# A change to a kernel

A Trainium2 kernel in raw Bass. Each change is traced through the code before it is run; then its result is given, and at the end why.

## The inputs

From the reference program:

~~~python
D_MODEL = 1024
BATCH = 1
SEQ = 256
DEPTH = 2
CTX_LEN = 256
GRID_W = 64
N_HEADS = 8
HEAD_DIM = 64
ATT_W = N_HEADS * HEAD_DIM
WIN_ROWS = 8
WIN_COLS = 16
HY_W = 512
HY_ORDER = 2
HY_SHORT = 3
HY_EMB = 33
HY_BANDS = (HY_EMB - 1) // 2
HY_FILT = 64
HY_DECAY_TARGET = 1e-2
HY_FAST_PCT = 0.3
HY_SLOW_PCT = 1.5
HY_MAX_DECAY = math.log(HY_DECAY_TARGET) / HY_FAST_PCT
HY_MIN_DECAY = math.log(HY_DECAY_TARGET) / HY_SLOW_PCT
HY_DECAY_SHIFT = 0.05
PROJ_W = 3 * ATT_W + 3 * HY_W + 2 * D_MODEL
D_FF = 2816
N_EXPERTS = 8
TOP_K = 2
N_DENSE = (DEPTH + 1) // 2
N_MOE = DEPTH // 2
N_MOD = 6
EPS = 1e-6
kernel_name = "hybrid_na_hyena_moe_dit_block"
_drawn_inputs = setup_inputs
def setup_inputs(seed: int = 0) -> dict:
    key = jax.random.key(seed)
    ks = jax.random.split(key, 32)
    f32 = jnp.float32
    def nrm(k, shape, s):
        return s * jax.random.normal(k, shape, f32)
    D = D_MODEL
    return {
        'x': nrm(ks[0], (BATCH, SEQ, D), 1.0),
        'c': nrm(ks[1], (BATCH, D), 1.0),
        'ctx': nrm(ks[2], (BATCH, CTX_LEN, D), 1.0),
        'c_ctx': nrm(ks[3], (D,), 1.0),
        'w_mod': nrm(ks[4], (DEPTH, D, N_MOD * D), 0.5 * D ** -0.5),
        'b_mod': nrm(ks[5], (DEPTH, N_MOD * D), 0.02),
        'norm1_g': 1.0 + nrm(ks[6], (DEPTH, D), 0.02),
        'norm2_g': 1.0 + nrm(ks[7], (DEPTH, D), 0.02),
        'w_in': nrm(ks[8], (DEPTH, D, PROJ_W), D ** -0.5),
        'rpb': nrm(ks[9], (DEPTH, N_HEADS, 2 * WIN_ROWS - 1, 2 * WIN_COLS - 1), 0.1),
        'hy_conv_w': nrm(ks[10], (DEPTH, HY_SHORT, 3 * HY_W), HY_SHORT ** -0.5),
        'hy_conv_b': nrm(ks[11], (DEPTH, 3 * HY_W), 0.02),
        'hy_w1': nrm(ks[12], (DEPTH, HY_EMB, HY_FILT), HY_EMB ** -0.5),
        'hy_b1': nrm(ks[13], (DEPTH, HY_FILT), 0.1),
        'hy_w2': nrm(ks[14], (DEPTH, HY_FILT, HY_FILT), HY_FILT ** -0.5),
        'hy_b2': nrm(ks[15], (DEPTH, HY_FILT), 0.1),
        'hy_w3': nrm(ks[16], (DEPTH, HY_FILT, HY_ORDER * HY_W), 0.05 * HY_FILT ** -0.5),
        'hy_freq': 1.0 + nrm(ks[17], (DEPTH, 2, HY_FILT), 0.02),
        'hy_bias': nrm(ks[18], (DEPTH, HY_ORDER, HY_W), 0.5),
        'w_pa': nrm(ks[19], (DEPTH, ATT_W, D), ATT_W ** -0.5),
        'w_pb': nrm(ks[20], (DEPTH, HY_W, D), HY_W ** -0.5),
        'w_o': nrm(ks[21], (DEPTH, D, D), D ** -0.5),
        'ffn_w1': nrm(ks[22], (N_DENSE, D, D_FF), D ** -0.5),
        'ffn_w3': nrm(ks[23], (N_DENSE, D, D_FF), D ** -0.5),
        'ffn_w2': nrm(ks[24], (N_DENSE, D_FF, D), D_FF ** -0.5),
        'moe_router': nrm(ks[25], (N_MOE, D, N_EXPERTS), D ** -0.5),
        'moe_w1': nrm(ks[26], (N_MOE, N_EXPERTS, D, D_FF), D ** -0.5),
        'moe_w3': nrm(ks[27], (N_MOE, N_EXPERTS, D, D_FF), D ** -0.5),
        'moe_w2': nrm(ks[28], (N_MOE, N_EXPERTS, D_FF, D), D_FF ** -0.5),
        'final_g': 1.0 + nrm(ks[29], (D,), 0.02),
    }
def setup_inputs(seed=0):
    import zlib
    import numpy as np
    out = dict(_drawn_inputs(seed))
    spreads = {}
    factors = {'norm1_g': 6.966,
     'norm2_g': 15.917,
     'rpb': 48.185,
     'hy_conv_b': 8.0,
     'hy_b1': 3.435,
     'hy_b2': 2.899,
     'hy_freq': 8.0,
     'final_g': 8.87}
    for name, (base, spread) in spreads.items():
        noise = np.random.default_rng([zlib.crc32(name.encode()), seed]).standard_normal(out[name].shape)
        drawn = base * np.exp(spread * noise) if base else spread * noise
        out[name] = __import__('jax').numpy.asarray(drawn.astype(out[name].dtype))
    for name, factor in factors.items():
        out[name] = (out[name] * factor).astype(out[name].dtype)
    return out
~~~

## The kernel

This version passes the check below. Parts that the changes do not touch are left out, as marked.

~~~python
import math
from contextlib import ExitStack
import numpy as np
import concourse.bass as bass
from concourse import mybir
F32 = mybir.dt.float32
R32 = mybir.dt.float32r
U32 = mybir.dt.uint32
ALU = mybir.AluOpType
ACT = mybir.ActivationFunctionType
AX = mybir.AxisListType.X
P = 128
D = 1024
DK = D // P
L = 256
TOK = 2 * L
PROJ = 5120
ATT_W, HY_W = 512, 512
OFF_U, OFF_GA, OFF_GB = 1536, 3072, 4096
HEADS, HD = 8, 64
GRID, WIN = 64, 16
RPB_R, RPB_C = 15, 31
FF = 2816
FK = FF // P
NE = 8
BLK = 256
NB = FF // BLK
NFFT = 384
BINS = 128
HALF = 64
EPS = 1e-6
SCALE = HD ** -0.5
NEG = -1e30
MAGIC = 1.5 * 2.0 ** 23
TWO_PI_PARTS = (6.28125, 0.0019350051879882812, 3.0199157663446036e-07)
PI_CLIP = 3.1415925
HTB = (1, 2, 3, 0)
SMALL = (("cc", 2 * DK), ("ident", P), ("b_mod", 96), ("norm1_g", 2 * DK), ("norm2_g", 2 * DK),
         ("final_g", DK), ("hy_conv_w", 72), ("hy_conv_b", 24), ("hy_bias", 16), ("moe_router", DK * 8))
SMALL_AT = {name: sum(c for _, c in SMALL[:i]) for i, (name, _) in enumerate(SMALL)}
N_SMALL = sum(c for _, c in SMALL)
POS_AT, FW1_AT, FW2_AT, FB_AT, N_MLP = 0, 256, 384, 448, 452
MOD_U, U_U, QKV_U, MERGE_U, WO_U, UP_U, DOWN_U = 24, 6, 6, 16, 4, 22, 16
MRING = 4
MCH = 48
# ... lines 46 to 51 stand in the diff
CAP, GRP = 96, 32
ROUNDS = 3
FF_W = (256, 256, 192)
UNIT_KB = 8
SLOTS_KB = (48, 56, 64, 72, 80, 88, 96, 108, 116, 163, 171, 0, 8, 16)
EARLY_SLOTS = 11
RING = len(SLOTS_KB)
GATHERS = ((0, 1), (2, 3, 4), (5, 6, 7))
GATHER_STEPS = (4, 8, 8)
GATHER_AT = {es[0]: i_ for i_, es in enumerate(GATHERS)}
GATHER_OF = {e_: i_ for i_, es in enumerate(GATHERS) for e_ in es}
SEQ = []
for e_ in range(8):
    SEQ += [(e_, "up1", 0), (e_, "up3", 0)] + [(e_ - 1, "down", 2)] * (e_ > 0)
    SEQ += [(e_, "up1", 1), (e_, "up3", 1), (e_, "down", 0), (e_, "up1", 2), (e_, "up3", 2), (e_, "down", 1)]
SEQ.append((7, "down", 2))
def units_of(kind, r):
    return 3 if kind == "down" and r == 2 else 4
FIRST = {s_: sum(units_of(*q_[1:]) for q_ in SEQ[:i_]) for i_, s_ in enumerate(SEQ)}
N_EXPERT_UNITS = sum(units_of(*q_[1:]) for q_ in SEQ)
def unit_bases():
    base, n = [{}, {}], 0
    for l in range(2):
        stages = [("u", U_U), ("qkv", QKV_U), ("merge", MERGE_U), ("wo", WO_U)]
        if l == 0:
            stages += [("up", UP_U), ("down", DOWN_U)]
        for name, count in stages:
            base[l][name] = n
            n += count
    return base, n
def build(nc, t, out):
    base, n_units = unit_bases()
    top = ExitStack()
    with top:
        def sem(name):
            return top.enter_context(nc.semaphore(name))
        def sb(stack, name, shape, dt=F32):
            return stack.enter_context(nc.sbuf_tensor(name, shape, dt))
        X = sb(top, "x_residual", [P, DK, TOK])
        small = sb(top, "small_inputs", [P, N_SMALL])
        def part_of(name, spec=None, **sizes):
            a = SMALL_AT[name]
            ap = small[:, a:a + dict(SMALL)[name]]
            return ap.rearrange(spec, **sizes) if spec else ap
        cvec = part_of("cc", "p (k s) -> p k s", s=2)
        ident = part_of("ident")
        bmod = part_of("b_mod")
        g1 = part_of("norm1_g", "p (l k) -> p l k", l=2)
        g2 = part_of("norm2_g", "p (l k) -> p l k", l=2)
        gf = part_of("final_g")
        cw = part_of("hy_conv_w", "p (l j m) -> p l j m", l=2, j=3)
        cb = part_of("hy_conv_b", "p (l m) -> p l m", l=2)
        hyb = part_of("hy_bias", "p (l o c) -> p l o c", l=2, o=2)
        router = part_of("moe_router", "p (k e) -> p k e", k=DK)
        ones = sb(top, "ones", [P, P])
        eps = sb(top, "eps", [P, 1])
        unused = sb(top, "unused", [P, 1])
        svec = sb(top, "svec", [P, DK, P // MRING])
        mod = sb(top, "modulation", [P, 2 * MCH, 2])
        na1 = sb(top, "norm1_scale", [P, DK, 2])
        na2 = sb(top, "norm2_scale", [P, DK, 2])
        rs = sb(top, "rms", [P, TOK])
        mrow = rs[:, 0:BLK]
        sq = sb(top, "squares", [P, 2, TOK])
        act1 = sb(top, "filter_act", [P, L])
        PS = top.enter_context(nc.psum_tensor("psum", [P, 8, 512], F32))
        st = ExitStack()
        raw = sb(st, "raw_units", [P, 2, 2048])
        WH = sb(st, "units_hi", [P, 2, 2048], R32)
        WL = sb(st, "units_lo", [P, 2, 2048], R32)
        m1 = ExitStack()
        mring = sb(m1, "mod_units", [P, MRING, 2048])
# ... lines 124 to 146 left out
        taps = place("filter_taps", 67, [P, 2, 2, HY_W])
# ... lines 148 to 233 left out
        md_row, md_tr, md_out = sem("md_row"), sem("md_turn"), sem("md_out")
# ... lines 235 to 265 left out
        def mslot(l, i, n):
            if (l, i) == (1, MTRIPS - 1):
# ... lines 268 to 286 left out
        pooled = [0, 6, 6, 6, 0, 0]
        adds_before = [sum(c - 1 for c in pooled[:q] if c) for q in range(6)]
# ... lines 289 to 305 left out
        def mod_rows_out(l, i):
            return PS[:, 6 if (l, i) == (1, MTRIPS - 1) else MODB, 0:BLK]
        def mod_turn_out(l, i):
            return PS[:, 6, BLK:2 * BLK] if (l, i) == (1, MTRIPS - 1) else PS[:, MTB, 0:BLK]
# ... lines 310 to 315 left out
        def _(sp):
# ... lines 317 to 328 left out
            for l in range(2):
# ... lines 330 to 350 left out
                else:
                    with sp.Fori(0, U_U // 2) as i:
                        for s in range(2):
                            free(b["u"] + 2 * i + s)
                            sp.wait_ge(n_pe, 8 * 2 + pooled[2])
# ... lines 356 to 375 left out
                    with sp.Fori(0, NB) as i:
                        for s, w in enumerate(("ffn_w1", "ffn_w3")):
                            free(b["up"] + 2 * i + s)
                            load(0, s, raw[:, s, :], unit(t[w], i))
                    def down_loads(i):
                        for s in range(2):
                            free(b["down"] + 2 * i + s)
                            load(0, s, raw[:, s, 0:11 * P], unit(t["ffn_w2"], 2 * i + s))
                    with sp.Fori(0, DK) as i:
                        down_loads(i)
            sp.wait_ge(unit_done, base[1]["wo"])
            sp.wait_ge(m_lo, 8)
            for n in range(MRING):
                sp.dma_start(mslot(1, MTRIPS - 1, n), t["w_mod"][1][MOD_U - MRING + n]).then_inc(m2_in[n], 16)
            def experts(g):
                for e, kind, r in SEQ:
                    for u in range(units_of(kind, r)):
                        n = unit_at(g, e, kind, r) + u
                        if n >= RING:
                            sp.wait_ge(e_use, n - RING + 1)
                        elif n == LATE_MOD_SLOT:
                            sp.wait_ge(md_pe, 2 * MOD_U)
                        elif n == EARLY_SLOTS:
                            sp.wait_ge(lo_done, n_units)
                            sp.wait_ge(unit_done, n_units)
                        if kind == "down":
                            into, src = ering[n % RING][:], t["moe_w2"][e, 4 * r + u]
                        elif r < 2:
                            into, src = ering[n % RING][:], t["moe_" + kind][e, 4 * r + u]
                        else:
                            into, src = ering[n % RING][:, 0:8 * FF_W[2]], t["moe_" + kind + "_rest"][e, u]
                        sp.dma_start(into, src).then_inc(e_in[n % RING], 16)
            experts(0)
            sp.wait_ge(flag_ready, 1)
            with sp.If(sp.value_load(overi[0:1, 0:1], min_val=0, max_val=1) == 1):
                experts(1)
                experts(2)
            for i in range(4):
                sp.wait_ge(o_ready, 2 * i + 2)
                sp.dma_start(out[2 * i * P:(2 * i + 2) * P].rearrange("(k p) t -> p k t", p=P),
                             X[:, 2 * i:2 * i + 2, L:TOK]).then_inc(out_done, 16)
            sp.wait_ge(out_done, 64)
        @block.gpsimd
        def _(pool):
            def load(dst, src, s):
                pool.dma_start(dst, src).then_inc(s, 16)
            load(small[:], t["small"], consts_in)
            def dft_loads():
                load(dftf[:], t["dftf"], dft_in)
                load(dfti[:], t["dfti"], dft_in)
            def square_add(q, k):
                c0 = norm_c0[q]
                pool.wait_ge(n_sq, 8 * q + k + 1)
                if k == 1 and q > 1:
                    pool.wait_ge(n_pe, 8 * q)
                if k > 1:
                    pool.wait_ge(n_add, adds_before[q] + k - 1)
                one = sq[:, 0, c0:TOK] if k == 1 else square_sum(q)
                nc.gpsimd.tensor_tensor(square_sum(q), one, sq[:, k % 2, c0:TOK], ALU.add).then_inc(n_add, 1)
            def mod1_loads(i):
                for n in range(MRING):
                    pool.wait_ge(md_pe, MOD_U + MRING * i + n - MRING + 1)
                    load(mring[:, n, :], t["w_mod"][1][MRING * i + n], m1_in[n])
            for l in range(2):
                if l == 1:
                    load(decays[1][:], t["decay"], tap_in[1])
                    load(dftks[1][:], t["dftk"], tap_in[1])
                    pool.wait_ge(unit_done, base[0]["down"])
                    mod1_loads(0)
                    for k in range(1, MTRIPS - 1):
                        mod1_loads(k)
                        if k > 1:
                            square_add(2, k - 1)
                    pool.wait_ge(md_pe, 2 * MOD_U - MRING)
                    load(fw3s[1], t["hy_w3"], tap_in[1])
                    for k in range(MTRIPS - 2, pooled[2]):
                        square_add(2, k)
                pool.wait_ge(unit_done, base[l]["u"] + 1 - l)
                dft_loads()
                pool.wait_ge(y_z, (4 if l == 0 else 6))
                pool.wait_ge(y_lo, (2 if l == 0 else 3))
                load(mask[:], t["mask"], bias_in)
                load(bias[:], t["rpb"][l], bias_in)
                for k in range(1, pooled[2 * l + 1]):
                    square_add(2 * l + 1, k)
            pool.wait_ge(unit_done, base[1]["wo"])
            load(tri[:], t["tri"], bias_in)
            load(iot[:], t["iota"], bias_in)
        @block.scalar
        def _(act):
            A = nc.scalar.activation
            def hi(u, s, half, n=2048):
                act.wait_ge(raw_in[s], 16 * half + 16)
                if not isinstance(u, int) or u >= 2:
                    act.wait_ge(unit_done, u - 1)
                A(WH[:, s, 0:n], raw[:, s, 0:n], ACT.Copy).then_inc(hi_done, 1)
            def gate_hi(u, i, j):
                act.wait_ge(raw_in[0], 16 * (u // 2) + 16)
                if j == 0:
                    act.wait_ge(half_done, i)
                else:
                    act.wait_ge(unit_done, u - 1)
                to, of = (w.rearrange("p (k j f) -> p k j f", j=2, f=P)[:, :, j, :] for w in (WH[:, 0, :], raw[:, 0, :]))
                A(to, of, ACT.Copy).then_inc(hi_done if j else half_hi, 1)
            def ahead_loop(b, i, stride, n):
                u0 = b + n + 2
                hi(u0 + stride * i, n % 2, u0 // 2 + (stride // 2) * i)
            def norm_square(q, k):
                c0 = norm_c0[q]
                if q >= 4:
                    if k >= 4:
                        act.wait_ge(n_pe, 8 * q + k - 3)
                    A(last_square(k), X[:, k, L:TOK], ACT.Square).then_inc(n_sq, 1)
                    return
                if 2 <= k < pooled[q] + 2:
                    act.wait_ge(n_add, adds_before[q] + max(1, k - 2))
                elif 8 * q + k >= 2:
                    act.wait_ge(n_pe, 8 * q + k - 1)
                slot = k % 2
                A(sq[:, slot, c0:TOK], X[:, k, c0:TOK], ACT.Square).then_inc(n_sq, 1)
            def root_table():
                A(unused[:], eps[:, 0:1], ACT.Sqrt)
            def norm_root(q):
                c0 = norm_c0[q]
                act.wait_ge(n_pe, 8 * q + 8)
                A(rs[:, c0:TOK], PS[:, 0 if q >= 4 else 7, c0:TOK], ACT.Sqrt, bias=eps[:, 0:1], scale=1.0 / D).then_inc(n_rt, 1)
            def norm_hi(q, shift, hh, first=0, count=2 * DK):
                mb = MCH * (q // 2) + shift * DK
                streams = range(1 if q == 3 else 0, 2)
                todo = [(k, s) for k in range(DK) for s in streams]
                for j in range(first, min(first + count, len(todo))):
                    k, s = todo[j]
                    it = items_before[q] + j
                    act.wait_ge(n_t, it + 1)
                    dst = hh[:, k, 0:L] if q == 3 else hh[:, k, s * L:(s + 1) * L]
                    A(dst, sq[:, it % 2, 0:L], ACT.Identity,
                      bias=mod[:, mb + k, s:s + 1]).then_inc(n_hi, 1)
            def spectrum_out(l, q):
                act.wait_ge(f_pe, 11 * l + 4 + q)
                A(spec[:, q // 5, q % 5, :], PS[:, spectrum_bank(l, q), :], ACT.Copy).then_inc(f_ac, 1)
            def filter_arg(j):
                act.wait_ge(f_pe, j + 1)
                A(arg[:, j, :], PS[:, 6, 0:L], ACT.Identity, bias=mlp[:, FB_AT + 2 * j:FB_AT + 2 * j + 1]).then_inc(f_ac, 1)
            def filter_sine(j):
                act.wait_ge(f_po, j + 1)
                A((act0, act1)[j][:], arg[:, j, :], ACT.Sin).then_inc(f_ac, 1)
            conv_items = 0
            att_n = att_q = 0
            for l in range(2):
                b = base[l]
# ... lines 526 to 775 left out
        def _(dve):
# ... lines 777 to 800 left out
            def mod_row(l, i):
                dve.wait_ge(md_pe, MOD_U * l + MRING * i + MRING)
                V_.tensor_copy(mod_rows(l, i), mod_rows_out(l, i)).then_inc(md_row, 1)
            def mod_out(l, i):
                dve.wait_ge(md_tr, MTRIPS * l + i + 1)
                m = bass.ds(MCH * l + 2 * MRING * i, 2 * MRING)
                turned = mod_turn_out(l, i).rearrange("p (j n x) -> p n j x", j=2, n=MRING)[:, :, :, 0:2]
                TT(mod[:, m, :].rearrange("p (n j) s -> p n j s", j=2), turned,
                   bmod[:, m].rearrange("p (n j) -> p n j", j=2).unsqueeze(3).to_broadcast([P, MRING, 2, 2]),
                   ALU.add).then_inc(md_out, 1)
            def mod_both(l, i):
                mod_row(l, i)
                mod_out(l, i)
# ... lines 814 to 846 left out
            for l in range(2):
# ... lines 848 to 861 left out
                if l == 0:
# ... lines 863 to 870 left out
                    dve.wait_ge(md_out, 2)
# ... lines 872 to 881 left out
                for n in range(U_U):
# ... lines 883 to 894 left out
                    if l == 0 and n < LATE_TRIP - 2:
                        mod_row(0, 2 + n)
                    if l == 0 and 1 <= n < LATE_TRIP - 1:
                        mod_out(0, 1 + n)
                if l == 0:
                    dve.wait_ge(md_out, LATE_TRIP)
# ... lines 901 to 978 left out
                        V_.tensor_reduce(nmax[:, n % 32:n % 32 + 1], S[:, n % 2, 0:width], AX, ALU.max,
                                         negate=True).then_inc(a_sc, 1)
                    if m >= 2 and m - 2 < len(steps) and steps[m - 2][1] == HEADS - 1:
                        n = att_n + m - 2
                        dve.wait_ge(a_ex, n + 1)
                        r0 = (n + 1 - HEADS) % 32
                        link(V_.reciprocal(rsum[:, r0:r0 + HEADS], psums[:, r0:r0 + HEADS]))
                        V_.tensor_copy(rs[:].rearrange("p (h d) -> p h d", h=HEADS),
                                       rsum[:, r0:r0 + HEADS].unsqueeze(2).to_broadcast([P, HEADS, HD])).then_inc(a_rb, 1)
                    if m >= 3 and m - 3 < len(steps) and steps[m - 3][1] == HEADS - 1:
                        dve.wait_ge(a_o, (att_n + m - 2) // 2)
                        link(V_.tensor_copy(ON[:], PS[:, 7, :]))
                        dve.wait_ge(a_ot, att_q + 1)
                        TT(ON[:], ON[:], PS[:, 6, :], ALU.mult).then_inc(a_on, 1)
                    if m >= 4 and steps[m - 4][1] == HEADS - 1:
                        qc = steps[m - 4][0]
                        dve.wait_ge(a_hi, att_q + 1)
                        TT(OAL[:, :, qc * P:(qc + 1) * P], ON[:].rearrange("p (c q) -> p c q", c=4),
                           OAH[:, :, qc * P:(qc + 1) * P].bitcast(F32), ALU.subtract).then_inc(a_lo, 1)
                        att_q += 1
                    i, r = divmod(m, per_pair)
                    if r == 0 and 1 <= i <= 4:
                        dve.wait_ge(g_sig, 4 * l + i)
                        dve.wait_ge(unit_done, b["merge"] + 2 * i)
                        STT(part[:, 2 * i - 2:2 * i, c0:TOK], sq[:, :, c0:TOK], 1.0, PS[:, 2:4, c0:TOK], ALU.add, ALU.mult).then_inc(g_part, 1)
                        merge_lo(2 * i + 1)
                    if r == half_at and i < 4:
                        gate_lo(b["merge"] + 2 * i + 2, 7 * l + i + 1, 0)
                    if r == low_at and i < 4:
                        gate_lo(b["merge"] + 2 * i + 2, 7 * l + i + 1, 1)
                att_n += len(steps)
                for i in range(4):
                    u = b["merge"] + 8 + 2 * i
                    sg, bank = sgs[i % 2], 4 * (i % 2)
                    if i < 3:
                        gate_lo(u + 2, 7 * l + 5 + i, 0)
                        gate_lo(u + 2, 7 * l + 5 + i, 1)
                    else:
                        merge_lo(16)
                    dve.wait_ge(m_sig, 4 * l + i + 1)
                    dve.wait_ge(unit_done, u + 2)
                    link(STT(sg[:, :, c0:TOK], sg[:, :, c0:TOK], 1.0, PS[:, bank + 2:bank + 4, c0:TOK], ALU.add, ALU.mult))
                    TT(sg[:, :, c0:TOK], sg[:, :, c0:TOK], part[:, 2 * i:2 * i + 2, c0:TOK], ALU.add).then_inc(m_sum, 1)
                    merge_lo(8 + 2 * i + 3)
                    dve.wait_ge(m_hi, 4 * l + i + 1)
                    STT(ML[:, 2 * i:2 * i + 2, c0:TOK], sg[:, :, c0:TOK], 0.5, MH[:, 2 * i:2 * i + 2, c0:TOK].bitcast(F32),
                        ALU.mult, ALU.subtract).then_inc(m_lo, 1)
                for n in range(WO_U):
                    dve.wait_ge(unit_done, b["wo"] + n + 1)
                    for j in range(2):
                        for s in range(l, 2):
                            m = 2 * n + j
                            cols = slice(s * L, (s + 1) * L)
                            last = STT(X[:, m, cols], PS[:, 2 * (n % 2) + j, cols], mod[:, MCH * l + GATE1 * DK + m, s:s + 1],
                                       X[:, m, cols], ALU.mult, ALU.add)
                    last.then_inc(evac, 1)
                    if l == 0 or n < 2:
                        lo(b["wo"] + n + 2, n % 2)
                norm_reciprocal(2 * l + 1)
                if l == 0:
                    norm_lo(1, SHIFT2, na2, HH, HL)
                    for credit in (up_mid, up_lo):
                        dve.nop().then_inc(credit, 1)
                    mod_both(0, LATE_TRIP)
                    with dve.Fori(0, NB) as i:
                        lo(b["up"] + 2 * i + 2, 0)
                        lo(b["up"] + 2 * i + 3, 1)
                        dve.wait_ge(up_silu, i + 2)
                        dve.wait_ge(unit_done, b["up"] + 2 * i + 2)
                        TT(sq[:, :, :], sq[:, :, :], PS[:, 2:4, :], ALU.mult).then_inc(up_mid, 1)
                        dve.wait_ge(up_hi, i + 1)
# ... lines 1050 to 1061 stand in the diff
                        for s in range(2):
                            cols = slice(s * L, (s + 1) * L)
                            last = STT(X[:, m, cols], PS[:, m % 2, cols], mod[:, GATE2 * DK + m, s:s + 1],
# ... lines 1065 to 1070 stand in the diff
                    mod_row(1, MTRIPS - 1)
            def tokens_lo(hf):
                for c in range(2):
                    dve.wait_ge(h_ev, 2 * hf + c + 1)
                    TT(HTL[:, c, hf * 512:(hf + 1) * 512], PS[:, HTB[2 * hf + c], :],
                       HTH[:, c, hf * 512:(hf + 1) * 512].bitcast(F32), ALU.subtract).then_inc(h_lo, 1)
            def each_expert(ap, shape):
                return ap.unsqueeze(3).to_broadcast(shape)
            dve.wait_ge(bias_in, 16 * 6)
            dve.wait_ge(r_pe, 1)
            link(V_.tensor_copy(logits[:], PS[:, 4:6, 0:NE]))
            for c in range(2):
                last = V_.max(tv[:, c, :], logits[:, c, :])
            link(last)
            for c in range(2):
                last = V_.max_index(ti[:, c, :], tv[:, c, :], logits[:, c, :])
            link(last)
            link(V_.tensor_copy(tif[:], ti[:]))
            four = [P, 2, 2, NE]
            link(TT(oh[:, :, 0:2, :], iot[:, 0:NE].unsqueeze(1).unsqueeze(1).to_broadcast(four),
                    each_expert(tif[:, :, 0:2], four), ALU.is_equal))
            TT(msk[:], oh[:, :, 0, :], oh[:, :, 1, :], ALU.add).then_inc(r_mask, 1)
            TT(gt[:, :, 0:1], tv[:, :, 1:2], tv[:, :, 0:1], ALU.subtract).then_inc(r_top, 1)
            dve.wait_ge(r_mask, 1)
            link(TS(rank[:], msk[:], -1000.0, 1000.0, ALU.mult, ALU.add))
            tokens_lo(0)
            mod_out(1, MTRIPS - 1)
            dve.wait_ge(r_rank, 1)
            link(TT(rank[:], rank[:], PS[:, 5, 0:2 * NE].rearrange("p (c e) -> p c e", c=2), ALU.add))
            def gate_weights():
                dve.wait_ge(r_ev, 1)
                link(TS(gt[:, :, 2:3], gt[:, :, 1:2], 1.0, None, ALU.add))
                link(V_.reciprocal(gt[:, :, 2:3], gt[:, :, 2:3]))
                link(TT(gt[:, :, 3:4], gt[:, :, 1:2], gt[:, :, 2:3], ALU.mult))
                link(TT(oh[:, :, 2:4, :], oh[:, :, 0:2, :], each_expert(gt[:, :, 2:4], four), ALU.mult))
                link(TT(wex[:], oh[:, :, 2, :], oh[:, :, 3, :], ALU.add))
            def overflow():
                dve.wait_ge(r_cnt, 1)
                link(V_.tensor_reduce(over[:, 0:1], PS[:, 4, 0:NE], AX, ALU.max))
                TS(overi[:, 0:1], over[:, 0:1], CAP + 0.5, None, ALU.is_gt).then_inc(flag_ready, 1)
                dve.wait_ge(flag_ready, 1)
            def experts(g):
                def gathered(i):
                    for j in range(1, GATHER_STEPS[i], 2):
                        dve.wait_ge(g_pe, gather_steps_before(g, i) + j + 1)
                        V_.tensor_copy(*gather_out(i, j)).then_inc(g_dve, 1)
                def product(e, r):
                    n = ROUNDS * (NE * g + e) + r
                    dve.wait_ge(e_silu, n + 1)
                    dve.wait_ge(e_use, done_at(g, e, "up3", r))
                    if n:
                        dve.wait_ge(e_tr, 2 * n)
                    w = FF_W[r]
                    TT(mid[:, :, 0:w], sil[:, :, 0:w], up_out(2, w), ALU.mult).then_inc(e_mid, 1)
                def turned(e, r):
                    n = ROUNDS * (NE * g + e) + r
                    dve.wait_ge(e_tr, 2 * n + 2)
                    if r:
                        dve.wait_ge(e_use, done_at(g, e, "down", r - 1))
                    elif e:
                        dve.wait_ge(e_use, done_at(g, e - 1, "down", 2))
                    if r == 2:
                        V_.tensor_copy(midT[:, 4:6, :], PS[:, 7, 0:2 * CAP].rearrange("p (t j) -> p t j", t=2)).then_inc(e_t1, 1)
                    else:
                        of = PS[:, 7, 0:ROUNDS * P].rearrange("p (r j) -> p r j", r=ROUNDS)
                        V_.tensor_copy(midT[:, 4:7, :], of[:, :, 0:CAP])
                        V_.tensor_copy(midT[:, 7, :].rearrange("p (r j) -> p r j", r=ROUNDS), of[:, :, CAP:P]).then_inc(e_t1, 1)
                def weighted(e):
                    dve.wait_ge(e_use, done_at(g, e, "down", 2))
                    if e:
# ... lines 1141 to 1218 left out
        def _(pe):
# ... lines 1220 to 1236 left out
            def norm_sums(q, ks=range(DK)):
                c0 = norm_c0[q]
                for k in ks:
                    if k < pooled[q] - 1:
                        continue
                    if k == pooled[q] - 1:
                        pe.wait_ge(n_add, adds_before[q] + pooled[q] - 1)
                        MM(PS[:, 7, c0:TOK], ones[:], square_sum(q), start=True, stop=False).then_inc(n_pe, pooled[q])
# ... lines 1245 to 1247 left out
            def mod_units(l, i):
                if l or i:
                    pe.wait_ge(md_row, MTRIPS * l + i)
                rows = P // MRING
                for k in range(DK):
                    for n in range(MRING):
                        if k == 0 and (l, i) == (1, MTRIPS - 1):
                            pe.wait_ge(m2_in[n], 16)
                        elif k == 0 and l:
                            pe.wait_ge(m1_in[n], 16 * (i + 1))
                        elif k == 0 and i:
                            pe.wait_ge(m0_in[n], 16 * i)
                        elif k == 0:
                            pe.wait_ge(m_in[n], 16)
                        last = MM(mod_rows_out(l, i)[n * rows:(n + 1) * rows], svec[:, k, :],
                                  mslot(l, i, n)[:, k * BLK:(k + 1) * BLK], start=k == 0, stop=k == DK - 1)
                        if k == DK - 1:
                            last.then_inc(md_pe, 1)
            def mod_turn(l, i):
                pe.wait_ge(md_row, MTRIPS * l + i + 1)
                if l or i:
                    pe.wait_ge(md_out, MTRIPS * l + i)
                for j in range(2):
                    last = TR(mod_turn_out(l, i)[:, j * P:(j + 1) * P], mod_rows(l, i)[:, j * P:(j + 1) * P], ident)
                last.then_inc(md_tr, 1)
# ... lines 1273 to 1280 left out
            def hyena_inputs(l):
                for n in range(U_U):
# ... lines 1283 to 1289 left out
                    if l == 0 and 1 <= n < LATE_TRIP - 1:
                        mod_turn(0, 1 + n)
                    if l == 0 and n < LATE_TRIP - 2:
                        mod_units(0, 2 + n)
            def filter_taps(l):
                pe.wait_ge(tap_in[l], 16 * 3)
                r = slice(64 * l, 64 * l + 64)
                for o in range(2):
                    for pc in range(2):
                        last = MM(PS[:, 2 * l + 2 * o + pc, :], act1[r, pc * P:(pc + 1) * P], fw3s[l][r, o, :],
                                  start=True, stop=True)
                last.then_inc(f_pe, 1)
# ... lines 1302 to 1342 left out
            filter_taps(0)
# ... lines 1344 to 1346 left out
            mod_units(0, 0)
            filter_spectra(0, 2, 3)
            mod_turn(0, 0)
            filter_spectra(0, 3, 6)
            mod_units(0, 1)
            filter_spectra(0, 6, 7)
            mod_turn(0, 1)
# ... lines 1354 to 1356 left out
            for l in range(2):
                b = base[l]
                c0 = 0 if l == 0 else L
                pe.wait_ge(md_out, MTRIPS * 2 - 1 if l else 2)
# ... lines 1361 to 1365 left out
                pe.wait_ge(md_out, MTRIPS * 2 - 1 if l else LATE_TRIP)
# ... lines 1367 to 1519 left out
                    if m >= 3 and steps[m - 3][1] == HEADS - 1:
                        sums_turn(min(m, len(steps)))
                        att_q += 1
                att_n += len(steps)
                pe.wait_ge(a_lo, att_q)
                for i in range(4):
                    u, bank = b["merge"] + 8 + 2 * i, 4 * (i % 2)
                    if i:
                        pe.wait_ge(half_lo, 7 * l + 4 + i)
                        if i >= 2:
                            pe.wait_ge(m_sig, 4 * l + i - 1)
                        for j in range(2):
                            if j:
                                ready(u)
                            for k in range(DK):
                                last = mm3(PS[:, bank + j, c0:TOK], WH[:, 0, cols(0, k, j)], WL[:, 0, cols(0, k, j)],
                                           HH[:, k, c0:TOK], HL[:, k, c0:TOK], k == 0, k == DK - 1)
                            if j == 0 and i < 3:
                                last.then_inc(half_done, 1)
                        last.then_inc(unit_done, 1)
                    ready(u + 1)
                    if i == 0:
                        pe.wait_ge(g_part, 4 * l + 4)
                    if i >= 2:
                        pe.wait_ge(m_sum, 4 * l + i - 1)
                    features(1, bank + 2, c0, OAH, OAL, range(4)).then_inc(unit_done, 1)
                for n in range(WO_U):
                    ready(b["wo"] + n)
                    pe.wait_ge(evac, evb[l]["wo"] + n - 1)
                    if n == 0:
                        for k in range(DK):
                            if k % 2 == 0:
                                pe.wait_ge(m_lo, 4 * l + 1 + k // 2)
                            for j in range(2):
                                last = mm3(PS[:, j, c0:TOK], WH[:, 0, cols(0, k, j)], WL[:, 0, cols(0, k, j)],
                                           MH[:, k, c0:TOK], ML[:, k, c0:TOK], k == 0, k == DK - 1)
                    else:
                        last = features(n % 2, 2 * (n % 2), c0, MH, ML)
                    last.then_inc(unit_done, 1)
                    if n:
                        norm_sums(2 * l + 1, (2 * n - 2, 2 * n - 1))
                norm_sums(2 * l + 1, (DK - 2, DK - 1))
                if l == 0:
                    mod_units(0, LATE_TRIP)
                    ready(b["up"])
                    pe.wait_ge(evac, evb[0]["wo"] + WO_U)
                    streamed(1, 0).then_inc(unit_done, 1)
                    def up_second(i):
                        ready(b["up"] + 2 * i + 1)
                        pe.wait_ge(up_mid, i + 1)
                        features(1, 2, 0, HH, HL).then_inc(unit_done, 1)
                    up_second(0)
                    mod_turn(0, LATE_TRIP)
                    with pe.Fori(1, NB) as i:
                        ready(b["up"] + 2 * i)
                        pe.wait_ge(up_silu, i + 1)
                        features(0, 0, 0, HH, HL).then_inc(unit_done, 1)
                        up_second(i)
                    pe.wait_ge(up_silu, NB + 1)
                    for m in range(DK):
                        pe.wait_ge(evac, evb[l]["down"] + m - 1)
                        for s in range(2):
                            ready(b["down"] + 2 * m + s)
                            for n in range(11):
                                w = slice(n * P, (n + 1) * P)
                                k = 11 * s + n
                                if m == 0 and k % 2 == 0:
                                    pe.wait_ge(up_lo, k // 2 + 2)
                                last = mm3(PS[:, m % 2, :], WH[:, s, w], WL[:, s, w], MDH[:, k, :], MDL[:, k, :],
                                           k == 0, k == FK - 1)
# ... lines 1590 to 1602 stand in the diff
                pe.wait_ge(n_hi, items_before[3] + k + 1)
                for c in range(2):
                    last = MM(PS[:, 4 + c, 0:NE], mo_h[:, k, c * P:(c + 1) * P], router[:, k, :], start=k == 0, stop=k == DK - 1)
                if k == DK - 1:
                    last.then_inc(r_pe, 1)
                for c in range(2):
                    turned = TR(PS[:, HTB[2 * (k // 4) + c], k % 4 * P:(k % 4 + 1) * P], mo_h[:, k, c * P:(c + 1) * P], ident)
                    if k % 4 == 3:
                        turned.then_inc(h_tr, 1)
            mod_turn(1, MTRIPS - 1)
            pe.wait_ge(r_mask, 1)
            MM(PS[:, 5, 0:2 * NE], tri[:], msk[:].rearrange("p c e -> p (c e)"), start=True, stop=True)
            MM(PS[:, 5, NE:2 * NE], ones[:], msk[:, 0, :], start=False, stop=True, skip_group_check=True).then_inc(r_rank, 1)
            MM(PS[:, 4, 0:NE], ones[:], msk[:, 0, :], start=True, stop=False)
            MM(PS[:, 4, 0:NE], ones[:], msk[:, 1, :], start=False, stop=True).then_inc(r_cnt, 1)
            pe.wait_ge(h_ev, 2)
            pe.wait_ge(h_lo, 2)
            def experts(g):
                def gather(i):
                    first, n = GATHERS[i][0], len(GATHERS[i])
                    kp, before = DK // GATHER_STEPS[i], gather_steps_before(g, i)
                    for j in range(GATHER_STEPS[i]):
                        if i == 0 and g == 0 and j == 2:
                            pe.wait_ge(h_ev, 4)
                            pe.wait_ge(h_lo, 4)
                        if j >= 2:
                            pe.wait_ge((g_act, g_dve)[j % 2], (before + j) // 2)
                        elif i:
                            pe.wait_ge((e_t0, e_t1)[j % 2], ROUNDS * (NE * g + first - 1) + 2)
                        for kk in range(kp):
                            k = kp * j + kk
                            for h, src in enumerate((HTH, HTL)):
                                for c in range(2):
                                    ins = MM(PS[:, 6 + j % 2, kk * n * CAP:(kk + 1) * n * CAP], src[:, c, k * P:(k + 1) * P],
                                             sel[:, c, first:first + n, :], start=h + c == 0, stop=h + c == 2)
                        ins.then_inc(g_pe, 1)
                def arrived(n):
                    pe.wait_ge(e_in[n % RING], 16 * (n // RING + 1))
                def up(e, kind, r):
                    n, m = unit_at(g, e, kind, r), ROUNDS * (NE * g + e) + r
                    w, bank = FF_W[r], (0, 2)[kind == "up3"]
                    if m:
                        pe.wait_ge(e_mid if kind == "up3" else e_silu, m)
                    if kind == "up1" and r == 0 and e in GATHER_AT:
                        pe.wait_ge(g_act, gather_steps_before(g, GATHER_AT[e] + 1) // 2)
                        pe.wait_ge(g_dve, gather_steps_before(g, GATHER_AT[e] + 1) // 2)
                    at = e - GATHERS[GATHER_OF[e]][0]
                    for u in range(4):
                        arrived(n + u)
                        W = ering[(n + u) % RING][:, 0:8 * w].rearrange("p (k c f) -> p k c f", k=2, c=4)
                        for kk in range(2):
                            k = 2 * u + kk
                            for rr in range(ROUNDS):
                                o = part_out(bank, rr, w)
                                for q in range(4):
                                    s, c = (q, rr) if q < 3 else (rr, 3)
                                    ins = MM(o[GRP * q:GRP * (q + 1), :], G[:, k, at, GRP * s:GRP * (s + 1)], W[:, kk, c, :],
                                             start=k == 0 and rr % 2 == 0, stop=k == DK - 1, skip_group_check=True)
                        ins.then_inc(e_use, 1)
                def turn(e, r):
                    n = ROUNDS * (NE * g + e) + r
                    pe.wait_ge(e_mid, n + 1)
                    for h in range(2):
                        if r == 0 and e == 0:
                            pe.wait_ge(p_w, g + 1)
                        elif r == 1 and e:
                            pe.wait_ge(sc_ev, 4 * (NE * g + e - 1) + 3 + h)
                        else:
                            pe.wait_ge((e_t0, e_t1)[h], n)
                            if r == 2 and e + 1 in GATHER_AT:
# ... lines 1673 to 1761 left out
                if g == 0:
                    pe.wait_ge(md_out, 2 * MTRIPS)
# ... lines 1764 to 1912 left out
~~~

## The check

Each version is built for the chip and then run in the instruction-level simulator with its race detector on. The run must end, and the outputs must be finite and agree with the reference within bounds. A version can fail by a data race, a semaphore race, a deadlock, NaN or inf, wrong values, a read of memory that it has not written, or a refusal by the build. The simulator fills memory that was never written with NaN and refuses most reads of bytes that still belong to an earlier tile.

## Change 1, to the kernel above

~~~diff
--- before.py
+++ after.py
@@ -46,6 +46,7 @@
 MTRIPS = MOD_U // MRING
 MODB, MTB = 4, 5
 LATE_MOD_SLOT = 7
+DOWN_TRIPS = {2: 0, 5: 1, 7: 2, 10: 3, 12: 4}
 LATE_TRIP = MTRIPS - 1
 QK_AT = [{0: (0,), 1: (1,), 2: (2,), 3: (3,)}, {0: (0, 1), 1: (2, 3)}]
 SHIFT1, SCALE1, GATE1, SHIFT2, SCALE2, GATE2 = range(6)
@@ -1050,12 +1051,14 @@
                         TT(MDL[:, bass.ds(2 * i, 2), :], sq[:, :, :], MDH[:, bass.ds(2 * i, 2), :].bitcast(F32),
                            ALU.subtract).then_inc(up_lo, 1)
                     dve.wait_ge(md_out, MTRIPS)
+                    def down_trip(h):
+                        if h in DOWN_TRIPS:
+                            mod_row(1, DOWN_TRIPS[h])
+                        if h - 1 in DOWN_TRIPS:
+                            mod_out(1, DOWN_TRIPS[h - 1])
                     for m in range(DK):
-                        if 1 <= m < MTRIPS:
-                            mod_row(1, m - 1)
                         lo(b["down"] + 2 * m + 2, 0, 11 * P if m < DK - 1 else 2048)
-                        if 1 <= m < MTRIPS:
-                            mod_out(1, m - 1)
+                        down_trip(2 * m)
                         if m == DK - 1:
                             decayed(1)
                         dve.wait_ge(unit_done, b["down"] + 2 * m + 2)
@@ -1065,6 +1068,7 @@
                                        X[:, m, cols], ALU.mult, ALU.add)
                         last.then_inc(evac, 1)
                         lo(b["down"] + 2 * m + 3, 1, 11 * P if m < DK - 1 else 2048)
+                        down_trip(2 * m + 1)
                     dve.wait_ge(md_out, 2 * MTRIPS - 1)
                 else:
                     norm_lo(3, SHIFT2, na2, None, None)
@@ -1590,13 +1594,13 @@
                             last.then_inc(unit_done, 1)
                             if s == 0 and m:
                                 norm_sums(2, [m - 1])
-                            if s == 0 and 1 <= m < MTRIPS:
-                                mod_turn(1, m - 1)
-                        if m < MTRIPS - 1:
-                            mod_units(1, m)
-                        if m == DK - 2:
-                            pe.wait_ge(md_out, 2 * MTRIPS - 1)
-                            filter_taps(1)
+                            if 2 * m + s - 1 in DOWN_TRIPS:
+                                mod_turn(1, DOWN_TRIPS[2 * m + s - 1])
+                            if 2 * m + s in DOWN_TRIPS:
+                                mod_units(1, DOWN_TRIPS[2 * m + s])
+                            if s == 0 and m == DK - 1:
+                                pe.wait_ge(md_out, 2 * MTRIPS - 1)
+                                filter_taps(1)
             mod_units(1, MTRIPS - 1)
             pe.wait_ge(n_rt, 4)
             for k in range(DK):
~~~

### Trace

1. The diff, in order.
 - Constants: new `DOWN_TRIPS = {2: 0, 5: 1, 7: 2, 10: 3, 12: 4}`, mapping half-trips of the down stage to modulation trips of layer 1.
 - DVE down loop: `mod_row(1, m - 1)` and `mod_out(1, m - 1)` for m = 1..5 are removed. `down_trip(2 * m)` comes after the first `lo`, and `down_trip(2 * m + 1)` after the second. Touches banks MODB = 4, MTB = 5 and 6 indirectly, `mod`, `md_row`, `md_out`.
 - PE down loop: `mod_turn` and `mod_units` are keyed by h = 2m + s. `filter_taps(1)` moves from the end of m = 6 to m = 7, s = 0. Touches banks 4, 5 and 2..5, `md_pe`, `md_tr`, `f_pe`.
 - Pool, ACT and SP programs are unchanged, so their waits on `md_pe` and `n_add` now meet a different PE order.

2. New PE schedule, by hand. MTRIPS = 24 // 4 = 6 and DK = 8, so h runs 0..15. `mod_units(1, i)` falls at h = 2, 5, 7, 10, 12 and `mod_turn(1, i)` at h = 3, 6, 8, 11, 13. Previously units fell after m = 0, 1, 2, 3, 4, that is after h = 1, 3, 5, 7, 9. Every trip is now later, and trip 4 moves from the end of m = 4 to m = 6, s = 0.

3. First trip, DVE against PE. At m = 1 DVE runs `lo(down+4)`, then `mod_row(1, 0)` waiting `md_pe` >= 28. PE reaches that after half 2, whose operands come from `lo(down+2)` in m = 0. Half 3 uses `lo(down+3)`, also issued in m = 0. PE `mod_turn(1, 0)` then waits `md_row` >= 7 and `md_out` >= 6. DVE's `md_out` >= MTRIPS wait before the loop gives 6, and `mod_row(1, 0)` gives 7. DVE `mod_out(1, 0)` sits at `down_trip(3)`, after the wait for `unit_done` >= down + 4, which half 3 supplies before the turn. No cycle between these two engines.

4. Middle trip, h = 7 and 8. PE `mod_units(1, 2)` waits `md_row` >= 8. DVE's `mod_row(1, 1)` is `down_trip(5)` at the end of m = 2, which precedes it. `mod_turn(1, 2)` at h = 8 waits `md_out` >= 8, and DVE's `mod_out(1, 1)` is `down_trip(6)`, m = 3. It needs `md_tr` >= 8 from the turn at h = 6. Ordered.

5. Could bank 4 be overwritten while being read? Trip i starts after `md_row` >= 6 + i, counting the copy out of trip i - 1. The turn in bank 5 waits `md_out` >= 6 + i. Both hazards are covered by those waits. `filter_taps(1)` writes banks 4 + pc and up through 2l + 2o + pc = 2..5, behind `md_out` >= 11; DVE's last `mod_out(1, 4)` at `down_trip(13)` makes it 11.

6. Next, Pool. Its program for l = 1 is `mod1_loads(0)`, then for k = 1..4 `mod1_loads(k)` and, for k > 1, `square_add(2, k - 1)`. Load i, slot n waits `md_pe` >= 24 + 4i + n - 3.
 - `mod1_loads(2)` ends at 32 (trip 1, h = 5), then add 1.
 - `mod1_loads(3)` ends at 36 (trip 2, h = 7), then add 2.
 - `mod1_loads(4)` ends at 40 (trip 3, h = 10), then add 3.
 After that, `pool.wait_ge(md_pe, 2 * MOD_U - MRING)` asks for 44, and only afterwards does `for k in range(MTRIPS - 2, pooled[2])` run adds 4 and 5.

7. Do ACT's squares stall on this? `norm_square(2, k)` waits `n_add` >= 5 + max(1, k - 2), since `adds_before[2]` = 5. k = 2 needs add 1 (after trip 1 at h = 5, same m). k = 4 needs add 2 (h = 7). k = 5 needs add 3 (h = 10, also m = 5). None needs a PE step later than its own m, and up to k = 5 these waits are met.

8. Who waits for adds 4 and 5? In PE at m = 6, s = 0 the printed order is `last.then_inc(unit_done, 1)`, then `norm_sums(2, [m - 1])`, then the `mod_turn` test, then the `mod_units` test. With k = 5 and `pooled[2]` = 6, `k == pooled[q] - 1` is true, so it executes `pe.wait_ge(n_add, adds_before[q] + pooled[q] - 1)`, which is 5 + 5 = 10. Only after that wait can `mod_units(1, 4)` at h = 12 be issued.

9. Values at that point. `n_add`: 5 from q = 1, plus adds 1, 2, 3 = 8. `md_pe`: 24 from layer 0 plus 4 x 4 from trips 0..3 = 40. Pool is stopped at `md_pe` >= 44, and the only increments from 40 to 44 come from `mod_units(1, 4)`, behind PE's wait. PE is stopped at `n_add` >= 10, and the only increments from 8 to 10 come from adds behind Pool's wait. Each engine's stream is in order and neither wait has another supplier: `n_add` is incremented only by `square_add`, `md_pe` only by `mod_units` among the printed lines, and both totals match the constants. The cycle closes on every schedule.

10. Was this open before? Trip 4 used to be issued at the end of m = 4, so `md_pe` reached 44 before m = 6, and Pool could pass to adds 4 and 5. The move to h = 12, behind `norm_sums(2, [5])`, is what closes the loop.

11. Remaining places. `filter_taps(1)` at h = 14 waits for `tap_in[1]` >= 48, whose third load `fw3s[1]` also follows Pool's 44; it is never reached. `mslot` is left out, but its arguments are unchanged.

12. Weighing: trips 0..3 trace cleanly, and nothing printed there races. At m = 6, s = 0 PE and Pool wait on each other with certainty, and DVE and ACT stop behind them. The forecast is a deadlock.

Verdict before the run: it deadlocks (chance of passing: 2 in 100).

### Result

The version deadlocked.

~~~text
DeadlockException: Deadlock detected!
simulate(): machine quiescent with 12 timeline(s) still parked — deadlock:
  Core 0: PL waits for PE, PE waits for PL.
  The program has branches, so an instruction said to be still to come may never run.
  Core 0: PL is stuck at I-2103 (DMACopy, kernel.py:422): md_pe (Sem132) is 40 and must be >= 44. PE I-9532 (Matmult, kernel.py:1266) would add 1, but comes 31 instructions after I-9497, where PE is stuck; 7 more instructions would add to it.
  Core 0: PE is stuck at I-9497 (EventSemaphore, just before kernel.py:1248): n_add (Sem144) is 8 and must be >= 10. PL I-2106 (TensorTensor, kernel.py:435) would add 1, but comes 2 instructions after I-2103, where PL is stuck; 6 more instructions would add to it.
  Core 0: ACT is stuck at I-2744 (Activation, kernel.py:472): unit_done (Sem112) is 67 and must be >= 68. PE I-9569 (Matmult, kernel.py:1228) would 
~~~

## Trying a fix

Steps 8 and 9 found it: PL waits `md_pe` 44 and has 40, PE waits `n_add` 10 and has 8. The message's ACT line is cut. PE must issue `mod_units(1, 4)` before `norm_sums(2, [5])`; exchanging them keeps every entry of `DOWN_TRIPS`.

~~~diff
--- before.py
+++ after.py
@@ -1593,10 +1593,10 @@
                                            k == 0, k == FK - 1)
                             last.then_inc(unit_done, 1)
-                            if s == 0 and m:
-                                norm_sums(2, [m - 1])
                             if 2 * m + s - 1 in DOWN_TRIPS:
                                 mod_turn(1, DOWN_TRIPS[2 * m + s - 1])
                             if 2 * m + s in DOWN_TRIPS:
                                 mod_units(1, DOWN_TRIPS[2 * m + s])
+                            if s == 0 and m:
+                                norm_sums(2, [m - 1])
                             if s == 0 and m == DK - 1:
                                 pe.wait_ge(md_out, 2 * MTRIPS - 1)
~~~

At h = 12 `mod_units(1, 4)` needs `md_row` 10 and loads released by `md_pe` 40, both available. It brings 44, Pool makes adds 4 and 5, and PE passes `n_add` 10. The earlier `norm_sums` calls return without work, and banks 4 and 7 are disjoint. `filter_taps(1)` then finds `md_out` 11 from h = 13. The remaining risk is a left-out ACT or `decayed(1)` wait on the later `f_pe`, which is likely harmless. Chance of passing: 88 in 100.

The patched version passed the check.

The run confirms that the cycle is gone and nothing behind it failed, in the simulator and not on a chip. The patch cures the fault and keeps every `DOWN_TRIPS` entry; only `norm_sums(2, [5])` moves behind trip 4's matmuls. "PE must issue" is too strong: Pool's adds 4 and 5 could instead precede its `md_pe` wait. The forecast's remark on ACT and `decayed(1)` guessed at left-out lines.

## Why change 1 failed

The rule is that each engine's own stream is followed in order, so a wait holds everything behind it. The code and the message decide it. Before the change, trip 4 was protected by its place at the end of m = 4, ahead of the wait at m = 6, s = 0. A chip would hang too: the Trainium skill's page "Debugging Trainium Hangs" names an unsatisfiable set of semaphore waits as a usual cause (not run).

The trace in hindsight. The forecast was right, by the real cause. Steps 6, 8 and 9 decided it, and the message's count of further adds fits them: add 5 of q = 2 plus five of q = 3 make 6 more.

Step 5 is false in "writes banks 4 + pc and up": with l = 1, `2 * l + 2 * o + pc` gives 2 and 3 for o = 0, then 4 and 5 for o = 1. Its range 2..5 is right. Step 1 is false in naming bank 6 for the DVE change: `mod_rows_out` and `mod_turn_out` use bank 6 only for trip 5 of layer 1, and the moved trips are 0 to 4.

The message prints ACT parked; its visible part does not show DVE, but the printed code does: `mod_row(1, 4)` in `down_trip(12)` waits for `md_pe` >= 44, which DVE cannot pass. Step 11's wait on `tap_in[1]` is met in the patched version. Step 11 rests on the unchanged arguments of the left-out `mslot`.

To carry over. When work that increments a semaphore is moved later in one engine's stream, list each wait it now follows, and check that the engine supplying that wait is not held by the moved increments, directly or through another engine, before its supplying instruction.
